# Transformer block with adaptive norms, two gated attention branches and MLP

A Trainium2 kernel in Tile, and a series of changes to it. Each change is traced through the code, then its result is given.

The kernel splits fp32 operands into F32R high and low parts and forms most products from three matmuls, as in `mm3`. During attention the tensor queue is kept in code order by `tc.manual_schedule`, while Tile orders the other engines and grants slots. Projection, gate and branch units are Python generators that `fill` advances one step at a time between the score, transpose and value matmuls, and `after` queues small follow-up jobs a fixed number of steps later. Every eighth step `fill` also advances `ada_rows`, which loads modulation weights, accumulates them on VectorE and hands the sum to `ada_spread` for four matmuls. PSUM banks are shared by the tags `f`, `s`, `t` and `v`, and long-lived SBUF tensors such as the `hT` parts sit in the pool `big` under tags that later stages take over.

## The inputs

The reference program's inputs, by name, type and shape:

~~~text
x: float32 [1, 512, 1024]
c: float32 [1, 1024]
w_ada: float32 [1, 1024, 6144]
b_ada: float32 [1, 6144]
norm1_g: float32 [1, 1024]
w_in: float32 [1, 1024, 4352]
swa_sinks: float32 [1, 8]
diff_lambda: float32 [1, 4, 64]
diff_subln_g: float32 [1, 128]
w_branch_swa: float32 [1, 512, 1024]
w_branch_diff: float32 [1, 512, 1024]
w_out: float32 [1, 1024, 1024]
norm2_g: float32 [1, 1024]
w_up: float32 [1, 1024, 5632]
conv_w: float32 [1, 3, 2816]
conv_b: float32 [1, 2816]
w_down: float32 [1, 2816, 1024]
final_g: float32 [1024]
~~~

## The kernel

This version passes the check below. Parts that the changes do not touch are left out, as marked.

~~~python
from contextlib import ExitStack
import concourse.bass as bass
import concourse.tile as tile
from concourse import mybir
from concourse.masks import make_identity
from concourse._compat import with_exitstack
F32 = mybir.dt.float32
F32R = mybir.dt.float32r
AF = mybir.ActivationFunctionType
ALU = mybir.AluOpType
PSUM = bass.MemoryType.PSUM
P = 128
D = 1024
S = 512
KT = D // P
NT = S // P
DFF = 2816
FT = DFF // P
EPS = 1e-6
NEG = -1e30
LAM_INIT = 0.2
SWA_PAIRS = 4
DIFF_HEADS = 4
WB = 3
HP = 100000
ST = 6
ADA_LAG = 1
ADA_EVERY = 8
ADA_EASY = 20
ADA_START = 4
V_LAG = 13
STAT_LAG = 10
NORM_LAG = 16
SWA_FILL = (2, 2, 5, 2, 2, 2, 2, 3)
DIFF_FILL = (3, 2, 4, 2)
WARM = 14
GROUPS = ((0,), (1,), (2,), (3,), (4,), (5,), (6,), (7,))
AC_CUT = 7
MOD_AT = 2
COL_KA = 512
COL_VA = 640
COL_QD = 768
COL_KD = 1280
COL_VD = 1792
COL_GA = 2304
COL_GD = 3328
# ... lines 47 to 69 left out
):
# ... lines 71 to 73 left out
    def pool(name, bufs=1, space=None, stack=ctx):
        kw = {} if space is None else {"space": space}
        return stack.enter_context(tc.tile_pool(name=name, bufs=bufs, reuse_waits="tile", **kw))
# ... lines 77 to 80 left out
    def bank(tag, bufs, shape, name, dt=F32):
        return ps.tile(shape, dt, tag=tag, bufs=bufs, name=name)
    def fbank(name):
        return bank("f", 2, [P, S], name)
    def sbank(name, shape=(P, S)):
        return bank("s", 3, list(shape), name)
    def tbank(name, shape=(P, S)):
        return bank("t", 2, list(shape), name)
    def vbank(name):
        return bank("v", 1, [P, S], name)
    def raw_tile(shape, name):
        return wp.tile(shape, F32, tag="raw", bufs=4, name=name)
    def split_pair(raw, shape, name):
        hi = wp.tile(shape, F32R, tag="whi", bufs=WB, name=name + "_h")
        lo = wp.tile(shape, F32R, tag="wlo", bufs=WB, name=name + "_l")
        split(hi, lo, raw)
        return hi, lo
    def split(hi, lo, src):
        nc.scalar.copy(hi, src)
        nc.vector.tensor_sub(lo, src, hi.bitcast(F32))
    def mm3(o, lh, ll, rh, rl, start, stop):
        nc.tensor.matmul(o, lh, rh, start=start, stop=False)
        nc.tensor.matmul(o, lh, rl, start=False, stop=False)
        nc.tensor.matmul(o, ll, rh, start=False, stop=stop)
    def mm3_rows(groups):
        for a, b, start, stop in ((0, 0, True, False), (0, 1, False, False), (1, 0, False, True)):
            for o, lhs, rhs in groups:
                nc.tensor.matmul(o, lhs[a], rhs[b], start=start, stop=stop)
    ident = cpool.tile([P, P], F32, name="ident")
    make_identity(nc, ident)
    ones = cpool.tile([P, P], F32, name="ones")
    nc.gpsimd.memset(ones, 1.0)
    warm = cpool.tile([P, 1], F32, name="warm")
    nc.vector.memset(warm, 0.0)
    nc.scalar.activation(warm, warm, AF.Exp)
    mhalf = cpool.tile([P, 4], F32, name="mhalf")
    nc.gpsimd.memset(mhalf, -0.5)
    qsc = cpool.tile([P, 4], F32, name="qsc")
# ... lines 119 to 121 left out
    dsw = cpool.tile([P, 256], F32, name="dsw")
# ... lines 123 to 125 left out
    ddf = cpool.tile([P, 512], F32, name="ddf")
    nc.gpsimd.iota(ddf, [[1, 512]], base=-384, channel_multiplier=-1, allow_small_or_imprecise_dtypes=True)
    nc.gpsimd.affine_select(ddf, ddf, [[-1, 512]], ALU.is_ge, NEG, base=384, channel_multiplier=1)
    crow8 = cpool.tile([8, P], F32, name="crow8")
    nc.sync.dma_start(crow8, c.rearrange("o (a p) -> (o a) p", p=P))
    NR = 16 + 8 + 1
    rows = cpool.tile([NR, P], F32, name="rows")
# ... lines 133 to 135 left out
    crow = cpool.tile([88, P], F32, name="crow")
    sink = cpool.tile([P, 8], F32, name="sink")
    lamv = cpool.tile([P, 4, 64], F32, name="lamv")
    pc8 = tbank("pc8", (P, 8))
    nc.tensor.transpose(pc8, crow8, ident[:8, :8])
    def rstd_start(ssq, n, d, wpool, plus=None):
        ms = wpool.tile([P, n], F32, tag="rs_a", bufs=3, name="ms")
# ... lines 143 to 146 left out
        r0 = wpool.tile([P, n], F32, tag="rs_c", bufs=3, name="r0")
        nc.gpsimd.tensor_tensor(r0, ms, mhalf[:, :n], ALU.pow)
        return ms, r0
    def rstd_end(dst, ms, r0, n, wpool):
        t = wpool.tile([P, n], F32, tag="rs_b", bufs=3, name="rt")
# ... lines 152 to 157 left out
    def rstd_m2(dst, ssq, n, d, wpool, plus=None):
        rstd_end(dst, *rstd_start(ssq, n, d, wpool, plus), n, wpool)
    def parts_of(n):
        a = big.tile([P, 6, S], F32R, tag=f"h{n}A", name=f"hT{n}A")
        b = big.tile([P, 2, S], F32R, tag=f"h{n}B", name=f"hT{n}B")
        return [a[:, k] for k in range(6)] + [b[:, k] for k in range(2)]
# ... lines 164 to 166 left out
    xn = pp.tile([P, NT, D], F32, name="xn")
    groups = GROUPS
    adaw, w0 = {}, {}
    def load_ada(g):
        k, m = g[0], len(g)
        aw = pp.tile([P, 2, KT, m * P], F32, tag="adaw", bufs=2, name=f"adaw{k}")
# ... lines 173 to 193 left out
    DONE = (0, 4, 2, 5, 1, 3)
# ... lines 195 to 197 left out
    cs = cpool.tile([P, 8], F32, name="cs")
# ... lines 199 to 204 left out
    cols = cpool.tile([P, NR], F32, name="cols")
# ... lines 206 to 211 left out
    def ac_ops(gi, lo, hi):
        g = groups[gi]
        if lo == 0:
            ac[gi] = [pp.tile([P, 2, len(g) * P], F32, tag=f"ac{b}", bufs=2, name=f"ac{gi}_{b}") for b in range(2)]
# ... lines 216 to 234 left out
    def finish_mod(gi, pas):
        for k, pa in zip(groups[gi], pas):
            m = pp.tile([P, 16], F32, tag="mod", bufs=3, name=f"mod{k}")
# ... lines 238 to 252 left out
    def split_hi(k):
        pl, nb = (wp, WB) if k % 2 == 0 else (pp, 2)
        wh = pl.tile([P, 768], F32R, tag="whi", bufs=nb, name=f"w0h{k}")
        wl = pl.tile([P, 768], F32R, tag="wlo", bufs=nb, name=f"w0l{k}")
# ... lines 257 to 268 left out
    def h_turn(k):
        pts[k] = tbank(f"xt{k}")
        for t in range(NT):
            nc.tensor.transpose(pts[k][:, t * P : (t + 1) * P], xn[:, t, k * P : (k + 1) * P], ident)
    def h_tile(k):
        hf = pp.tile([P, S], F32, tag="hf", bufs=2, name=f"hf{k}")
        for dst in (hTh[k], hf):
            nc.scalar.activation(dst, pts[k], AF.Identity, bias=mods[k][:, 1:2], scale=mods[k][:, 0:1])
        hfs[k] = hf
    def h_low(k):
        nc.vector.tensor_sub(hTl[k], hfs[k], hTh[k].bitcast(F32))
    def mm_k(k, part):
# ... lines 281 to 284 left out
        for i in DONE:
            for p in (1, 2) if last and part else (part,):
                lhs, rhs = ((wh, hTh), (wl, hTh), (wh, hTl))[p]
                nc.tensor.matmul(
                    acc6[i], lhs[:, i * P : (i + 1) * P], rhs[k], start=k == 0 and p == 0, stop=last and p == 2
                )
    def keep_warm(n):
        for i in range(n):
            nc.tensor.matmul(acc6[5][:, :P], ident, ones, start=True, stop=True)
    keep_warm(WARM)
    ac_ops(0, 0, KT)
    rst = pp.tile([P, NT], F32, name="rst")
    half = [None] * NT
    def stat(t):
        sq = pp.tile([P, D], F32, tag="sq", bufs=1, name=f"sq{t}")
        ss = pp.tile([P, 1], F32, tag="ss", bufs=4, name=f"ss{t}")
        nc.scalar.activation(sq, xn[:, t], AF.Square, accum_out=ss)
        half[t] = rstd_start(ss, 1, D, pp)
    HEAD = 256
    def normalise(t):
        rstd_end(rst[:, t : t + 1], *half[t], 1, pp)
        nc.vector.tensor_scalar_mul(xn[:, t, :HEAD], xn[:, t, :HEAD], rst[:, t : t + 1])
    pts[0] = tbank("xt0")
    def turn(t):
        nc.tensor.transpose(pts[0][:, t * P : (t + 1) * P], xn[:, t, 0:P], ident)
# ... lines 310 to 323 left out
    def scale_x(t):
        nc.scalar.activation(xn[:, t, HEAD:], xn[:, t, HEAD:], AF.Copy, scale=rst[:, t : t + 1])
    for gi, g in enumerate(groups):
        nxt = groups[gi + 1] if gi + 1 < len(groups) else ()
        for k in nxt:
            split_hi(k)
        if gi == 0:
            for t in range(NT):
                scale_x(t)
        if nxt:
            ac_ops(gi + 1, 0, AC_CUT)
        h_low(g[0])
        if nxt:
            ac_ops(gi + 1, AC_CUT, KT)
        for k in g:
            if k == g[0] and len(nxt) == 1:
                h_turn(nxt[0])
            for part in range(3):
                if part == MOD_AT and k == g[-1] and nxt:
                    pas = reduce_mod(gi + 1)
                    split_lo(nxt[0], 0)
                    finish_mod(gi + 1, pas)
                    split_lo(nxt[0], 1)
                    for n in nxt[1:]:
                        split_lo(n, 0)
                        split_lo(n, 1)
                    for n in nxt:
                        if len(nxt) > 1:
                            h_turn(n)
                        h_tile(n)
                mm_k(k, part)
            if k == g[0]:
                for n in g[1:]:
                    h_low(n)
    man.close()
    p1.close()
    at = ExitStack()
    ap = pool("att", stack=at)
    qa = big.tile([P, 4, 2, S], F32R, tag="qa", name="qa")
    ka = big.tile([P, 2, S], F32R, tag="kvA", name="ka")
    va = big.tile([P, 4, P], F32, tag="kvB", name="va")
    outa = [big.tile([P, 4, S], F32R, tag=f"out{g}", name=f"outa{g}") for g in "hl"]
    def evac(hi, lo, src, scale=None):
        if scale is None:
            nc.scalar.copy(hi, src)
            nc.vector.tensor_sub(lo, src, hi.bitcast(F32))
        else:
            nc.scalar.activation(hi, src, AF.Copy, scale=scale)
            nc.vector.scalar_tensor_tensor(lo, src, scale, hi.bitcast(F32), ALU.mult, ALU.subtract)
    def evac_q(i):
        evac(qa[:, i, 0], qa[:, i, 1], acc6[i], qsc[:, i : i + 1])
# ... lines 375 to 377 left out
    vT = ap.tile([P, S], F32, tag="tmp", bufs=2, name="vaT")
    nc.scalar.copy(vT, acc6[5])
    evac_q(1)
    def turn_va():
        pv = tbank("pva")
        for t in range(NT):
            nc.tensor.transpose(pv[:, t * P : (t + 1) * P], vT[:, t * P : (t + 1) * P], ident)
        nc.scalar.copy(va, pv.rearrange("p (t d) -> p t d", t=NT))
    pcv = tbank("pcv", (P, 88))
    nc.tensor.transpose(pcv, crow, ident[:88, :88])
    cv = cpool.tile([P, P], F32, name="cv")
    nc.vector.tensor_copy(cv[:, :88], pcv)
    lp = cpool.tile([P, 2, 64], F32, name="lp")
    ls = cpool.tile([P, 2], F32, name="ls")
    nlam = cpool.tile([P, 1], F32, name="nlam")
    nc.vector.tensor_mul(lp, lamv[:, 0:4:2], lamv[:, 1:4:2])
    nc.vector.reduce_sum(ls, lp, axis=mybir.AxisListType.X)
    nc.scalar.activation(ls, ls, AF.Exp)
    nc.vector.tensor_sub(nlam, ls[:, 1:2], ls[:, 0:1])
    nc.vector.tensor_scalar_add(nlam, nlam, -LAM_INIT)
    nsink = cpool.tile([P, 8], F32, name="nsink")
    nc.vector.tensor_scalar_mul(nsink, sink, -1.0)
    def load_cols(src, col, name):
        r = raw_tile([P, KT, P], name)
        nc.sync.dma_start(r, src[:, col : col + P].rearrange("(a p) n -> p a n", p=P))
        return split_pair(r, [P, KT, P], name)
    def proj(o, wts, rh, rl, sl=slice(0, S)):
        wh, wl = wts
        for k in range(KT):
            mm3(o[:, sl], wh[:, k], wl[:, k], rh[:, k, sl], rl[:, k, sl], k == 0, k == KT - 1)
    man = ExitStack()
    man.enter_context(tc.manual_schedule(engines={nc.tensor.engine}))
    units, loaded, later = [], [], []
    current, tick = [], [0]
    def prefetch():
        while units and len(loaded) < 2:
            load, run = units.pop(0)
            loaded.append((load(), run))
    def fill(n):
        for _ in range(n):
            if not current:
                prefetch()
                if loaded:
                    wts, run = loaded.pop(0)
                    current.append(run(wts))
                    if tick[0]:
                        prefetch()
            if tick[0] == 7:
                prefetch()
            if current:
                try:
                    next(current[0])
                except StopIteration:
                    current.clear()
            for e in list(later):
                e[0] -= 1
                if e[0] <= 0:
                    later.remove(e)
                    e[1]()
            tick[0] += 1
            if tick[0] >= ADA_START and tick[0] % ADA_EVERY == 0:
                next(ada, None)
    def after(n, fn):
        later.append([n, fn])
    def steps(o, wts, rhs, nk, k0=0, cl=slice(0, P)):
        wh, wl = wts
        for k in range(nk):
            mm3(o, wh[:, k, cl], wl[:, k, cl], rhs[0][k0 + k], rhs[1][k0 + k], k == 0, k == nk - 1)
            if k < nk - 1:
                yield
# ... lines 448 to 450 left out
    def swa_scores(i, blocks):
        if 0 in blocks:
            c = pairs[i] = Pair()
            c.mx, c.nm, c.lsum, c.es = (
                ap.tile([P, 2, NT], F32, tag=t, bufs=2, name=f"{t}{i}") for t in ("mx", "nm", "lsum", "es")
            )
            c.sb = [ap.tile([P, 2, P], F32, tag="st0", bufs=2, name=f"st{i}_0")]
            c.sb += [ap.tile([P, 2, 256], F32, tag="st", bufs=ST, name=f"st{i}_{n}") for n in range(1, NT)]
# ... lines 459 to 477 left out
        for n in blocks:
            w = P if n == 0 else 2 * P
            for j in range(2):
                with tc.high_priority(offset=HP):
                    c.last = nc.vector.tensor_tensor_reduce(
                        c.sb[n][:, j, :w], sps[n // 2, j][:, n % 2, :w], dsw[:, 256 - w : 256], 1.0, -3e38, ALU.add, ALU.max,
                        c.mx[:, j, n : n + 1],
                    )
    def swa_softmax(i):
        with tc.high_priority(offset=HP):
            c = pairs[i]
            for j in range(2):
                h = i + 4 * j
                slope = 2.0 ** -(h + 1)
                nc.vector.tensor_scalar(c.nm[:, j], c.mx[:, j], -slope, nsink[:, h : h + 1], ALU.mult, ALU.min)
                nc.scalar.activation(c.es[:, j], c.nm[:, j], AF.Exp, bias=sink[:, h : h + 1])
                for n in range(NT):
                    w = P if n == 0 else 2 * P
                    nc.scalar.activation(
                        c.sb[n][:, j, :w], c.sb[n][:, j, :w], AF.Exp, bias=c.nm[:, j, n : n + 1], scale=slope,
                        accum_out=c.lsum[:, j, n : n + 1],
                    )
                nc.vector.tensor_add(c.lsum[:, j], c.lsum[:, j], c.es[:, j])
                nc.vector.reciprocal(c.lsum[:, j], c.lsum[:, j])
                for n in range(NT):
                    w = P if n == 0 else 2 * P
                    nc.vector.tensor_scalar_mul(c.sb[n][:, j, :w], c.sb[n][:, j, :w], c.lsum[:, j, n : n + 1])
    def swa_transpose(i, j):
        c = pairs[i]
        pt = ap.tile([P, 1024], F32, tag="aTh" if j == 0 else "aTl", bufs=2, name=f"pT{i}_{j}")
        for b in range(2):
            wb = 512 if b == 0 else 384
            tp = tbank(f"tp{i}_{j}_{b}")
            for m in range(wb // P):
                kb, n = 2 * b + m // 2, 2 * b + m // 2 + m % 2
                off = (kb - max(0, n - 1)) * P
                nc.tensor.transpose(tp[:, m * P : (m + 1) * P], c.sb[n][:, j, off : off + P], ident)
            with tc.high_priority(offset=HP):
                c.copied = nc.scalar.copy(pt[:, b * 512 : b * 512 + wb], tp[:, :wb])
        c.pT.append(pt)
    def swa_values(i):
        o = vbank(f"oa{i}")
        for kb in (0, 2, 1, 3):
            w = P if kb == 3 else 2 * P
            for j in range(2):
# ... lines 523 to 527 left out
                )
        with tc.high_priority(offset=HP):
            evac(outa[0][:, i], outa[1][:, i], o)
    heads = {}
    def add_head(h):
        def q(wts):
            t = heads[h] = ap.tile([P, 6, S], F32R, tag="qkv", bufs=2, name=f"qkv{h}")
# ... lines 535 to 537 left out
        def k(wts):
            t = heads[h]
            o = fbank(f"pk{h}")
            yield from steps(o, wts, hT, KT)
            evac(t[:, 2], t[:, 3], o)
        def v(wts):
            t = heads[h]
            o = fbank(f"pw{h}")
            yield from steps(o, wts, hT, KT)
            vT = ap.tile([P, S], F32, tag="tmp", bufs=2, name=f"vT{h}")
            with tc.high_priority(offset=HP):
                nc.scalar.copy(vT, o)
            def turn():
                pv = tbank(f"pv{h}")
                for m in range(NT):
                    nc.tensor.transpose(pv[:, m * P : (m + 1) * P], vT[:, m * P : (m + 1) * P], ident)
                evac(t[:, 4], t[:, 5], pv)
            after(V_LAG, turn)
        for run, col in ((q, COL_QD), (k, COL_KD), (v, COL_VD)):
            units.append((lambda col=col: load_cols(win, col + h * P, f"w{col}_{h}"), run))
    AW = 384
    def diff_scores(*ss):
        ops = []
        for s in ss:
            h, n = divmod(s, NT)
            t = heads[h]
            w = (n + 1) * P
            if n == 0:
                firsts[h] = [sbank(f"sd{h}_{m}", (P, 2, 256)) for m in range(2)]
            sps = [
                firsts[h][m][:, n, :w] if n < 2 else (vbank if n + m == 4 else sbank)(f"sd{h}_{n}_{m}")[:, :w]
                for m in range(2)
            ]
            mm3_rows([
                (
                    sps[m],
                    [t[64 * m : 64 * m + 64, b, n * P : (n + 1) * P] for b in range(2)],
                    [t[64 * m : 64 * m + 64, 2 + b, :w] for b in range(2)],
                )
                for m in range(2)
            ])
            ops.append((s, sps, w))
        for s, sps, w in ops:
            h, n = divmod(s, NT)
            mx = ap.tile([P, 2], F32, tag="dmx", bufs=3, name=f"dmx{h}_{n}")
            pm = []
            for m in range(2):
                st = ap.tile([P, w], F32, tag="st", bufs=ST, name=f"sd{h}_{n}_{m}")
                with tc.high_priority(offset=HP):
                    nc.vector.tensor_tensor_reduce(
                        st, sps[m], ddf[:, 512 - w : 512], 1.0, -3e38, ALU.add, ALU.max, mx[:, m : m + 1]
                    )
                pm.append(st)
            scored[s] = mx, pm
    def diff_softmax(s):
        with tc.high_priority(offset=HP):
            h, n = divmod(s, NT)
            slope = 2.0 ** (-2 * (h + 1))
            mx, pm = scored[s]
            lsum = ap.tile([P, 2], F32, tag="dls", bufs=3, name=f"dls{h}_{n}")
            nc.vector.tensor_scalar_mul(mx, mx, -slope)
            for m in range(2):
                nc.scalar.activation(
                    pm[m], pm[m], AF.Exp, bias=mx[:, m : m + 1], scale=slope, accum_out=lsum[:, m : m + 1]
                )
            nc.vector.reciprocal(lsum, lsum)
            nc.vector.tensor_mul(lsum[:, 1:2], lsum[:, 1:2], nlam)
            nc.vector.tensor_scalar_mul(pm[1], pm[1], lsum[:, 1:2])
            nc.vector.scalar_tensor_tensor(pm[0], pm[0], lsum[:, 0:1], pm[1], ALU.mult, ALU.add)
            probs[s] = pm[0]
    def diff_transpose(s):
        h, n = divmod(s, NT)
        if n == 0:
            aTs[h] = [ap.tile([P, 1664], F32R, tag=g, bufs=2, name=f"{g}{h}") for g in ("aTh", "aTl")]
        tp = tbank(f"td{h}_{n}")
        for k in range(n + 1):
            nc.tensor.transpose(tp[:, k * P : (k + 1) * P], probs[s][:, k * P : (k + 1) * P], ident)
        hi, lo = (a.rearrange("p (b q) -> p b q", q=P)[:, n : 4 * n + 1 : 3] for a in aTs[h])
        with tc.high_priority(offset=HP):
            evac(hi, lo, tp[:, : (n + 1) * P].rearrange("p (k q) -> p k q", q=P))
    def diff_values(h):
        t, (aTh, aTl) = heads[h], aTs[h]
        o = vbank(f"od{h}")
        for k in range(NT):
            q0 = k * P
            mm3(
                o[:, q0:], t[:, 4, k * P : (k + 1) * P], t[:, 5, k * P : (k + 1) * P],
                aTh[:, k * AW + q0 : k * AW + 512], aTl[:, k * AW + q0 : k * AW + 512],
                k == 0, k == NT - 1,
            )
        sq = ap.tile([P, S], F32, tag="tmp", bufs=2, name=f"sq{h}")
        of = ap.tile([P, S], F32, tag="of", bufs=2, name=f"of{h}")
        nc.scalar.activation(sq, o, AF.Square)
        nc.scalar.activation(of, o, AF.Copy, scale=sublnc)
        def stats():
            pss = tbank(f"pss{h}", (P, NT))
            for n in range(NT):
                nc.tensor.matmul(pss[:, n : n + 1], sq[:, n * P : (n + 1) * P], ones[:, 0:1], start=True, stop=True)
            rs = ap.tile([P, NT], F32, tag="drs", bufs=2, name=f"drs{h}")
            rstd_m2(rs, pss, NT, P, ap)
            def spread():
                rb = tbank(f"rb{h}")
                for n in range(NT):
                    nc.tensor.transpose(rb[:, n * P : (n + 1) * P], rs[:, n : n + 1].to_broadcast([P, P]), ident)
                nc.vector.tensor_mul(of, of, rb)
                split(outd[0][:, h], outd[1][:, h], of)
            after(NORM_LAG, spread)
        after(STAT_LAG, stats)
    mod_rows = tc.dram_tile([4, D], F32, name="mod_rows")
    def ada_load(idx, hf, k):
        c0 = (2 + idx) * D + hf * S
        r = raw_tile([P, 2, S], f"ra{idx}{hf}_{k}")
        nc.sync.dma_start(r, wada[k * P : (k + 2) * P, c0 : c0 + S].rearrange("(a p) n -> p a n", p=P))
        return r
    def ada_rows():
        todo = [(idx, hf, k) for idx in range(4) for hf in range(2) for k in range(0, KT, 2)]
        r = ada_load(*todo[0])
        yield
        for (idx, hf, k), job in zip(todo, todo[1:] + [None]):
            nxt = ada_load(*job) if job else None
            if k == 0:
                ac = big.tile([P, S], F32, tag=("sq2", "g2b1")[hf], name=f"arow{idx}{hf}")
            with tc.high_priority(offset=HP // 2) if tick[0] > ADA_EASY else ExitStack():
                for a in range(2):
                    cc = cs[:, k + a : k + a + 1]
                    if k + a == 0:
                        nc.vector.tensor_scalar_mul(ac, r[:, a], cc)
                    else:
                        nc.vector.scalar_tensor_tensor(ac, r[:, a], cc, ac, ALU.mult, ALU.add)
            if k == KT - 2:
                after(ADA_LAG, lambda idx=idx, hf=hf, ac=ac: ada_spread(idx, hf, ac))
            r = nxt
            yield
    def ada_spread(idx, hf, ac):
        pr = tbank(f"pr{idx}{hf}", (P, P))
        for g in range(4):
            gs = slice(32 * g, 32 * g + 32)
            nc.tensor.matmul(
                pr[gs], ones[:, gs], ac[:, g * P : (g + 1) * P], start=True, stop=True, tile_position=(0, 32 * g)
            )
        row = big.tile([P, P], F32, tag="g2b0", name=f"row{idx}{hf}")
        with tc.high_priority(offset=HP):
            nc.scalar.copy(row, pr)
        nc.gpsimd.dma_start(
            mod_rows[idx, hf * S : (hf + 1) * S].rearrange("(g n) -> g n", g=4), row[0:P:32]
        )
    pair_w = {}
    def add_gate_a(j):
        def gate(wts):
            o = fbank(f"pga{j}")
            yield from steps(o, wts, hT, KT)
            nc.scalar.activation(ta[:, j], o, AF.Tanh, scale=0.5)
        def load():
            if j % 2 == 0:
                r = raw_tile([P, 4, 2 * P], f"wba{j}")
                for a in range(2):
                    nc.sync.dma_start(
                        r[64 * a : 64 * a + 64],
                        wba[256 * a : 256 * a + 256, j * P : (j + 2) * P].rearrange("(i p) n -> p i n", p=64),
                    )
                pair_w["a"] = split_pair(r, [P, 4, 2 * P], f"wba{j}")
            return pair_w["a"]
        def branch(wts):
            o = fbank(f"pA{j}")
            rhs = [[outa[b][:, k] for k in range(4)] for b in range(2)]
            yield from steps(o, wts, rhs, 4, cl=slice(j % 2 * P, j % 2 * P + P))
            nc.vector.scalar_tensor_tensor(ta[:, j], ta[:, j], 1.0, o, ALU.add, ALU.mult)
        units.append((lambda: load_cols(win, COL_GA + j * P, f"wga{j}"), gate))
        units.append((load, branch))
    pairs, firsts, scored, probs, aTs = {}, {}, {}, {}, {}
    ada = ada_rows()
    add_head(0)
    add_head(1)
    fill(SWA_FILL[0])
    swa_scores(0, (0, 1))
    with tc.issue_after(pairs[0].last.ins):
        fill(SWA_FILL[1])
        swa_scores(0, (2, 3))
    with tc.issue_after(pairs[0].last.ins):
        swa_softmax(0)
        fill(1)
        evac_q(3)
        turn_va()
        fill(SWA_FILL[2] - 1)
    for i in range(SWA_PAIRS):
        more = i + 1 < SWA_PAIRS
        fill(SWA_FILL[3])
        if more:
            swa_scores(i + 1, range(NT))
        swa_transpose(i, 0)
        fill(SWA_FILL[4])
        swa_transpose(i, 1)
        fill(SWA_FILL[5])
        if more:
            with tc.issue_after(pairs[i].copied.ins):
                swa_softmax(i + 1)
        fill(SWA_FILL[6])
        swa_values(i)
        fill(SWA_FILL[7])
    while units or loaded or current:
        fill(1)
    outd = [big.tile([P, 4, S], F32R, tag=f"kv{x}", name=f"outd{x}") for x in "AB"]
    ta = big.tile([P, KT, S], F32, tag="qa", name="ta")
    for j in range(2):
        add_gate_a(j)
    diff_scores(0, 1)
    diff_softmax(0)
    diff_softmax(1)
    fill(DIFF_FILL[0])
    for s in range(4 * DIFF_HEADS):
        h, n = divmod(s, NT)
        if n == 0 and 0 < h < 3:
            add_head(h + 1)
        elif s == 12:
            add_gate_a(2)
            add_gate_a(3)
        fill(DIFF_FILL[1])
        nxt = (s + 1, s + 2) if n % 2 and s < 15 else ()
        if nxt:
            diff_scores(*nxt)
        fill(DIFF_FILL[2])
        diff_transpose(s)
        for z in nxt:
            diff_softmax(z)
        if n == 0 and h:
            diff_values(h - 1)
            fill(DIFF_FILL[3])
    for j in range(4, KT):
        add_gate_a(j)
    fill(4)
    diff_values(DIFF_HEADS - 1)
    while units or loaded or current:
        fill(1)
    at.close()
    bp = pool("mlp")
    def gpart(i, shape, name, dt=F32):
        return bp.tile(shape, dt, tag=f"gT{i}", name=name)
    mg = [[bp.tile([P, 2, S], F32R, tag="gx", bufs=5, name=f"mg{i}{b}") for b in "hl"] for i in range(2)]
    mg += [[bp.tile([P, 2, S], F32R, tag="gx", bufs=5, name="mg2h"), bp.tile([P, 2, S], F32R, tag="y", name="mg2l")]]
    mg += [[bp.tile([P, 2, S], F32R, tag="fgb", name="mg3h"), gpart(5, [P, 2, S], "mg3l", F32R)]]
# ... lines 778 to 780 left out
    def add_gate_d(j):
        def gate(wts):
            o = fbank(f"pgd{j}")
            yield from steps(o, wts, hT, KT)
            tds[j] = tdall[:, j % 3]
            nc.scalar.activation(tds[j], o, AF.Tanh, scale=0.5)
        units.append((lambda: load_cols(win, COL_GD + j * P, f"wgd{j}"), gate))
    def add_merge(j):
        def load():
            if j % 2 == 0:
                r = raw_tile([P, 4, 2 * P], f"wbd{j}")
                nc.sync.dma_start(r, wbd[:, j * P : (j + 2) * P].rearrange("(i p) n -> p i n", p=P))
                wb = gpart(3, [P, 2, 4, 2 * P], f"wbd{j}", F32R)
# ... lines 794 to 797 left out
        def branch(wts):
# ... lines 799 to 801 left out
            td = tds[j]
            nc.vector.scalar_tensor_tensor(td, td, 1.0, o, ALU.add, ALU.mult)
            nc.vector.tensor_add(td, td, ta[:, j])
            split(mgh[j], mgl[j], td)
# ... lines 806 to 811 left out
    while units or loaded or current or later:
        fill(1)
    for _ in ada:
        fill(1)
    while later:
        fill(1)
    man.close()
    def brow(dst, src):
        nc.gpsimd.dma_start(dst, src.partition_broadcast(P))
    TAIL = 3
# ... lines 822 to 828 left out
    m2 = bp.tile([40, P], F32, name="m2")
# ... lines 830 to 834 left out
    c2 = bp.tile([P, 40], F32, name="c2")
    nc.vector.tensor_copy(c2, pm2)
    nc.vector.tensor_add(c2[:, 0:16], c2[:, 0:16], c2[:, 16:32])
    s2c, a2c = c2[:, 0:8], c2[:, 8:16]
    nc.vector.scalar_tensor_tensor(a2c, a2c, 1.0, c2[:, 32:40], ALU.add, ALU.mult)
    nc.vector.tensor_scalar_mul(a2c, a2c, -0.5)
    x1 = big.tile([P, NT, D], F32, tag="qa", name="x1")
# ... lines 842 to 850 left out
    def load_rows(src, k, name, gate):
        r = raw_tile([P, D], name)
        nc.sync.dma_start(r, src[k * P : (k + 1) * P, :])
        nc.vector.tensor_mul(r, r, gate)
        return split_pair(r, [P, D], name)
# ... lines 856 to 877 left out
    bh = big.tile([P, 3, 4, 256], F32R, tag="hhA", name="bh")
    bl = big.tile([P, 3, 4, 256], F32R, tag="hlA", name="bl")
# ... lines 880 to 882 left out
    def add_and_stat(acc, dst, x, wpool, name):
        ss = []
        for hf in range(2):
            sl = slice(hf * S, (hf + 1) * S)
            nc.vector.tensor_add(dst[:, sl], x[:, sl], acc[hf])
            sq = wpool.tile([P, S], F32, tag="sq2", bufs=1, name=f"sq{name}{hf}")
            s1 = wpool.tile([P, 1], F32, tag="ss2", bufs=8, name=f"ss{name}{hf}")
            nc.scalar.activation(sq, dst[:, sl], AF.Square, accum_out=s1)
            if hf == 0:
                nc.vector.tensor_scalar(s1, s1, 1.0 / D, EPS, ALU.mult, ALU.add)
            ss.append(s1)
        rs = wpool.tile([P, 1], F32, tag="rs2", bufs=4, name=f"rs{name}")
        rstd_m2(rs, ss[1], 1, D, wpool, plus=ss[0])
        return rs
    NPR, H = FT // 2, S // 2
    upw = wup.rearrange("(h a p) n -> p h a n", h=2, a=4)
    def upblock(J, m, h):
        c0 = m * DFF + 2 * J * P
        return upw[:, h, :, c0 : c0 + 2 * P]
    early_w = [
        big.tile([P, 2, 4, 256], F32R, tag=g, name=f"early{i}") for i, g in enumerate(("kvA", "kvB", "outh", "outl"))
    ]
    W, R = {}, {}
    def load_raw(dst, blocks):
        nc.sync.dma_start(dst, upblock(*blocks[0]))
        for blk in blocks[1:]:
            nc.gpsimd.dma_start(dst, upblock(*blk), accum_op=ALU.add)
        return dst
    def gx4(name):
        return bp.tile([P, 4, 256], F32, tag="gx", bufs=5, name=name)
    def load_a(J, h):
        R[J, "a1%d" % (h + 1)] = load_raw(raw_tile([P, 4, 256], f"wa{J}_{h}"), [(J, 0, h)])
    def load_s1(J):
        R[J, "s1"] = load_raw(gx4(f"s1_{J}"), [(J, 1, 0), (J, 1, 1)])
    def load_s3(J):
        R[J, "s3"] = load_raw(gx4(f"s3_{J}"), [(J, 1, 0), (J, 0, 0)])
    def load_a22(J):
        R[J, "a22"] = load_raw(gx4(f"a22_{J}"), [(J, 1, 1)])
    SRC = dict(p1="a11", m5="s1", m6="s1", p2="a12", m7="s3", p3="s1", p4="a22")
    def sum_w(J, name):
        src = R[J, SRC[name]]
        nc.vector.tensor_add(src, src, R[J, "a11" if name == "m6" else "a12"])
    def cast_w(J, name):
        W[J, name] = [
            wp.tile([P, 4, 256], F32R, tag=g, bufs=WB, name=f"{name}_{J}_{g}") for g in ("whi", "wlo")
        ]
        nc.scalar.copy(W[J, name][0], R[J, SRC[name]])
    def low_w(J, name):
        hi, lo = W[J, name]
        nc.vector.tensor_sub(lo, R[J, SRC[name]], hi.bitcast(F32))
# ... lines 933 to 951 left out
    tt = [
        big.tile([P, 2, 4, 256], F32R, tag=g, name=f"t{i + 1}") for i, g in enumerate(("kvA", "kvB", "outh", "outl"))
    ]
    b11, b21 = (big.tile([P, 4, 256], F32, tag=f"h{g}B", name=f"braw{n}") for g, n in (("h", "11"), ("l", "21")))
# ... lines 956 to 959 left out
    T = dict(
# ... lines 961 to 985 left out
    def conv_bias(J, u):
        j = 2 * J + u
        nc.scalar.activation(grow(j), av[J][:, u], AF.Identity, bias=cv[:, 66 + j : 67 + j], scale=cv[:, 44 + j : 45 + j])
    def conv_taps(J, u):
        j, a, cc = 2 * J + u, av[J][:, u], grow(2 * J + u)
        nc.vector.scalar_tensor_tensor(cc[:, 1:], a[:, : S - 1], cv[:, 22 + j : 23 + j], cc[:, 1:], ALU.mult, ALU.add)
        nc.vector.scalar_tensor_tensor(cc[:, 2:], a[:, : S - 2], cv[:, j : j + 1], cc[:, 2:], ALU.mult, ALU.add)
    def conv_gelu(J, u):
        nc.scalar.activation(grow(2 * J + u), grow(2 * J + u), AF.Gelu)
    def conv(J, u):
        conv_bias(J, u)
        conv_taps(J, u)
        conv_gelu(J, u)
    def behind(J, name):
        o = [] if name == "c22" else psum(J, name)
        g2 = g22[:, J % 2] if name in ("m5", "m7", "c22") else None
        if name == "p1":
            av[J] = big.tile([P, 2, S], F32, tag=("hhB", "hlB")[J % 2], name=f"a{J}")
        a = av[J]
        lo, hi = slice(0, H), slice(H, S)
        for u in range(2):
            cc = grow(2 * J + u)
            if name == "p1":
                nc.scalar.copy(a[:, u, lo], o[u])
            elif name == "m5":
                nc.scalar.copy(g2[:, u], o[u])
            elif name == "m6":
                nc.scalar.copy(a[:, u, hi], o[u])
            elif name == "p2":
                nc.vector.tensor_add(a[:, u, lo], a[:, u, lo], o[u])
            elif name == "m7":
                nc.vector.scalar_tensor_tensor(g2[:, u], g2[:, u], -1.0, o[u], ALU.mult, ALU.subtract)
            elif name == "p3":
                nc.vector.tensor_add(a[:, u, hi], a[:, u, hi], o[u])
            elif name == "p4":
                nc.vector.scalar_tensor_tensor(cc[:, lo], o[u], -1.0, cc[:, lo], ALU.mult, ALU.mult)
            elif name == "c22":
                nc.vector.tensor_mul(cc[:, hi], cc[:, hi], g2[:, u])
# ... lines 1024 to 1036 left out
    def add_x(t, hf):
        sl = slice(hf * S, (hf + 1) * S)
        nc.vector.tensor_add(x1[:, t, sl], x1[:, t, sl], oacc[t][hf])
    def square2(t, hfs=(0, 1)):
        for hf in hfs:
            sq = big.tile([P, S], F32, tag="sq2", name=f"sqo{t}{hf}")
            ssq[t, hf] = bp.tile([P, 1], F32, tag="ss2", bufs=8, name=f"sso{t}{hf}")
            nc.scalar.activation(sq, x1[:, t, hf * S : (hf + 1) * S], AF.Square, accum_out=ssq[t, hf])
    def norm_a(t):
        nc.vector.tensor_scalar(ssq[t, 0], ssq[t, 0], 1.0 / D, EPS, ALU.mult, ALU.add)
        r2[t] = rstd_start(ssq[t, 1], 1, D, bp, plus=ssq[t, 0])
    def norm_b(t):
        rs = bp.tile([P, 1], F32, tag="rs2", bufs=4, name=f"rso{t}")
        rstd_end(rs, *r2[t], 1, bp)
        xns[t] = xnp[t // 2][:, t % 2]
        return rs
    def norm_c(t, rs):
        nc.vector.tensor_scalar_mul(xns[t], x1[:, t], rs)
    def norm_halves(t, rs):
        nc.vector.tensor_scalar_mul(xns[t][:, :S], x1[:, t, :S], rs)
        nc.scalar.activation(xns[t][:, S:], x1[:, t, S:], AF.Copy, scale=rs)
# ... lines 1058 to 1071 left out
    def ks(g):
        return slice(2 * (g % 2), 2 * (g % 2) + 2)
# ... lines 1074 to 1084 left out
    def hi_t(i, src, q=slice(0, 4)):
        nc.scalar.copy(tt[i][:, 0, q], src[:, q])
    def lo_t(i, src, q=slice(0, 4)):
        nc.vector.tensor_sub(tt[i][:, 1, q], src[:, q], tt[i][:, 0, q].bitcast(F32))
# ... lines 1089 to 1095 left out
    def hi_early(i):
        nc.scalar.copy(W[1, f"p{i}"][0], R[1, f"a1{i}"])
    def lo_early(i, q):
        hi, lo = W[1, f"p{i}"]
        V.tensor_sub(lo[:, q], R[1, f"a1{i}"][:, q], hi[:, q].bitcast(F32))
# ... lines 1101 to 1167 left out
    def grow(j):
        return gT[j // 4][:, j % 4]
    g2b = [big.tile([P, S], F32, tag=f"g2b{hf}", name=f"g2b{hf}") for hf in range(2)]
    fgb = bp.tile([P, D], F32, tag="fgb", name="fgbr")
    pairs2 = bp.tile([P, 2 * S], F32, tag="y", name="pairs2")
# ... lines 1173 to 1294 left out
    for i, (J, name) in enumerate(slots):
# ... lines 1296 to 1309 left out
        if i == 20:
            g2bias = bp.tile([P, D], F32, tag="gx", bufs=5, name="g2bias")
# ... lines 1312 to 1328 left out
    cbuf = [big.tile([P, 2048], F32, tag=g, name=f"chain_{g}") for g in ("kvA", "kvB", "outh", "outl")]
# ... lines 1330 to 1333 left out
    s2 = big.tile([P, NPR, H], F32, tag="hhA", name="s2")
    s4 = big.tile([P, NPR, H], F32, tag="hlA", name="s4")
    second = {g: big.tile([P, 2, S], F32, tag=t, name=f"b22_{g}") for g, t in enumerate(("hhB", "hlB"))}
# ... lines 1337 to 1339 left out
    def wblock(g, a, hf):
        return wd4[:, grp[g][0] : grp[g][1], a, hf * S : (hf + 1) * S]
    def ablock(g, a, hf):
        return gT4[g][:, :, a, hf * H : (hf + 1) * H]
    def streamed(g):
        r = raw_tile([P, grp[g][1] - grp[g][0], S], f"b21_{g}")
        nc.sync.dma_start(r, wblock(g, 1, 0))
        return r
    def seconds(g):
        if g not in second:
            second[g] = raw_tile([P, grp[g][1] - grp[g][0], S], f"b22_{g}")
        nc.sync.dma_start(second[g], wblock(g, 1, 1))
        return second[g]
    def thirds(g):
        return second[g]
    for g in range(len(grp)):
        nc.sync.dma_start(chain[g], wblock(g, 0, 0))
    def chained(g):
        return chain[g]
    def add_s2(g):
        nc.vector.tensor_add(s2[:, grp[g][0] : grp[g][1]], ablock(g, 0, 1), ablock(g, 0, 0))
    def add_s4(g):
        sl = slice(*grp[g])
        nc.vector.tensor_sub(s4[:, sl], s2[:, sl], ablock(g, 1, 0))
    def add_s3(g):
        nc.vector.tensor_sub(ablock(g, 0, 1), s2[:, slice(*grp[g])], ablock(g, 1, 1))
# ... lines 1366 to 1376 left out
    def square(t, hf):
        sq = big.tile([P, S], F32, tag="sq2", name=f"sqd{t}{hf}")
        s1 = bp.tile([P, 1], F32, tag="ss2", bufs=8, name=f"ssd{t}{hf}")
        nc.scalar.activation(sq, x1[:, t, hf * S : (hf + 1) * S], AF.Square, accum_out=s1)
        parts[t, hf] = s1
    def stat_start(t):
        a, b = parts[t, 0], parts[t, 1]
        nc.vector.tensor_scalar(a, a, 1.0 / D, EPS, ALU.mult, ALU.add)
        parts[t] = rstd_start(b, 1, D, bp, plus=a)
    def stat_end(t):
        rs = bp.tile([P, 1], F32, tag="rs2", bufs=4, name=f"rsd{t}")
        rstd_end(rs, *parts[t], 1, bp)
        return rs
    def res(t, hf):
        return x1[:, t, hf * S : (hf + 1) * S]
    def gate(hf):
        return g2b[hf]
    def after_pass(name):
        V = nc.vector
# ... lines 1396 to 1408 left out
        elif name == "m7":
# ... lines 1410 to 1413 left out
            for u in two:
                def add(u=u):
                    V.tensor_add(res(2 + u, 1), res(2 + u, 1), e2[:, u])
                    square(2 + u, 1)
                yield add
            for u in two:
                def gain(u=u):
                    V.tensor_mul(e2[:, u], res(2 + u, 1), fgb[:, S:])
                    stat_start(u)
                yield gain
        elif name == "p3":
# ... lines 1425 to 1428 left out
            for u in two:
                def add(u=u):
                    V.tensor_add(res(u, 1), res(u, 1), e[:, u])
                    square(u, 1)
# ... lines 1433 to 1435 left out
        elif name == "p2":
            for u in two:
                yield lambda u=u: V.tensor_mul(m1[:, u], dX[u], gate(0))
            for u in two:
                def add(u=u):
                    V.tensor_add(res(u, 0), res(u, 0), m1[:, u])
                    square(u, 0)
# ... lines 1443 to 1445 left out
    def last_mul(u, sl=slice(0, S)):
        nc.vector.tensor_mul(m1[:, u, sl], dW[u][:, sl], gate(0)[:, sl])
    def last_add(u, sl=slice(0, S)):
        nc.vector.tensor_add(res(2 + u, 0)[:, sl], res(2 + u, 0)[:, sl], m1[:, u, sl])
        sq = big.tile([P, S], F32, tag="sq2", name=f"sqe{u}_{sl.start}")
        s1 = bp.tile([P, 1], F32, tag="ss2", bufs=8, name=f"sse{u}_{sl.start}")
        nc.scalar.activation(sq[:, sl], res(2 + u, 0)[:, sl], AF.Square, accum_out=s1)
        return s1
    def last_gain(u, sl=slice(0, S)):
        nc.vector.tensor_mul(m1[:, u, sl], res(2 + u, 0)[:, sl], fgb[:, sl])
    def partial(s1, plus=EPS):
        nc.vector.tensor_scalar(s1, s1, 1.0 / D, plus, ALU.mult, ALU.add)
        return s1
    def last_scale(u, rs):
        nc.vector.tensor_scalar_mul(res(2 + u, 0), m1[:, u], rs)
        nc.sync.dma_start(od[(2 + u) * P : (3 + u) * P, :S], res(2 + u, 0))
    def last_scale2(u, rs, q):
        nc.scalar.activation(res(2 + u, 1), e2[:, u], AF.Copy, scale=rs)
        q.dma_start(od[(2 + u) * P : (3 + u) * P, S:], res(2 + u, 1))
    def last_rows(todo):
# ... lines 1466 to 1486 left out
        rs0 = bp.tile([P, 1], F32, tag="rs2", bufs=4, name="rse0")
# ... lines 1488 to 1495 left out
        rs1 = bp.tile([P, 1], F32, tag="rs2", bufs=4, name="rse1")
# ... lines 1497 to 1501 left out
    def prepare(i, g):
# ... lines 1503 to 1505 left out
        wh = wp.tile([P, n, S], F32R, tag="whi", bufs=WB, name=f"{name}wh{g}")
        wl = wp.tile([P, n, S], F32R, tag="wlo", bufs=WB, name=f"{name}wl{g}")
        ax = bp.tile([P, 2, n, H], F32R, tag="gx", bufs=5, name=f"{name}a{g}")
# ... lines 1509 to 1529 left out
    NG = len(grp)
    HOLD = 3
    EACH = {3: (0, 2, 2, 2, 1, 1), 4: (0, 0, 1, 1, 2, 2), 5: (0, 0, 2, 2, 2, 2), 6: (0, 0, 2, 2, 2, 2)}
# ... lines 1533 to 1549 left out
_INS = [
# ... lines 1551 to 1553 left out
_OUTS = [((1, 512, 1024), "float32")]
def kernel(**inputs):
# ... lines 1556 to 1560 left out
    for name in _INS:
        a = _np.ascontiguousarray(inputs[name])
        arrays[f"in_{name}_dram"] = a
        args.append(nc.dram_tensor(f"in_{name}_dram", a.shape, mybir.dt.from_np(a.dtype), kind="ExternalInput").ap())
    for i, (shape, dtype) in enumerate(_OUTS):
        dt = mybir.dt.from_np(_np.dtype(dtype))
        args.append(nc.dram_tensor(f"out_{i}_dram", shape, dt, kind="ExternalOutput").ap())
# ... lines 1568 to 1572 left out
~~~

## The check

Each version is built for the chip and then run in the instruction-level simulator with its race detector on. The run must end, and the outputs must be finite and agree with the reference within bounds. A version can fail by a data race (a PSUM bank conflict among them), a semaphore race, a deadlock, NaN or inf, wrong values, a read of memory that it has not written, or a refusal by the build. The simulator fills memory that was never written with NaN and refuses most reads of bytes that still belong to an earlier tile. Tile gives a tile its slot at its first write; tiles of one tag take their slots in the order in which the code first writes them, while other ready work may be reordered; a deadlock over slots is found when the kernel is built.

## Change 1, to the kernel above

~~~diff
--- before.py
+++ after.py
@@ -545,8 +545,7 @@
             o = fbank(f"pw{h}")
             yield from steps(o, wts, hT, KT)
             vT = ap.tile([P, S], F32, tag="tmp", bufs=2, name=f"vT{h}")
-            with tc.high_priority(offset=HP):
-                nc.scalar.copy(vT, o)
+            nc.scalar.copy(vT, o)
             def turn():
                 pv = tbank(f"pv{h}")
                 for m in range(NT):
~~~

The ScalarE copy of `o` into `vT` in `v` is issued at ordinary priority instead of under `tc.high_priority(offset=HP)`. Two things are to be checked: whether the `f` bank behind `o` is freed without needing a tensor instruction that stands behind its next user, and whether the `tmp` slots pass between `vT` and `sq` only after `turn` and `stats` have read them.

`fbank` has `bufs=2`, so the bank behind `pw{h}` is next wanted by the second unit after `v`. `nc.scalar.copy(vT, o)` needs the 24 matmuls of `steps` (`KT` = 8, three each), which stand before that unit's matmuls on the tensor queue, and a `tmp` slot. Other ready ScalarE work can now go first, but priority adds no dependency, so only the slot could tie the copy to a later matmul.

`tmp` has two slots, first written in the order `vaT`, `vT0`, `vT1`, `sq0`, `vT2`, `sq1`, `vT3`, `sq2`, `sq3`. `vT1` needs `vaT` gone, and `turn_va` reads that in the prologue. `vT2` and `vT3` need the preceding `vT` gone: its `turn` comes within `V_LAG` = 13 steps, while the next head's `k` and `v` alone take 16. Successive calls of `diff_values` inside the loop are 26 steps apart, and `stats` reads `sq` after `STAT_LAG` = 10. Each slot passes on after transposes or matmuls already placed, so the copy completes and the bank is freed.

Verdict: it passes the check.

Result: the version passed the check.

## Change 2, to the kernel above

~~~diff
--- before.py
+++ after.py
@@ -676,8 +676,7 @@
                 pr[gs], ones[:, gs], ac[:, g * P : (g + 1) * P], start=True, stop=True, tile_position=(0, 32 * g)
             )
         row = big.tile([P, P], F32, tag="g2b0", name=f"row{idx}{hf}")
-        with tc.high_priority(offset=HP):
-            nc.scalar.copy(row, pr)
+        nc.scalar.copy(row, pr)
         nc.gpsimd.dma_start(
             mod_rows[idx, hf * S : (hf + 1) * S].rearrange("(g n) -> g n", g=4), row[0:P:32]
         )
~~~

The ScalarE copy of `pr` into `row` in `ada_spread` is issued at ordinary priority instead of under `tc.high_priority(offset=HP)`. Two things are to be checked: whether the `t` bank of `pr` is freed without needing a tensor instruction behind the next `tbank` user, and whether each `row` in `g2b0` is written only after the DMA into `mod_rows` has read the previous one.

`tbank` has `bufs=2`, so the second `t` tile after `pr` may have to wait for `nc.scalar.copy(row, pr)`. That copy reads `pr`, written by four matmuls, one per 32-partition quadrant, printed directly above it. Its other need is the `row` slot in `g2b0`. Neither input comes from a matmul placed behind a later `tbank` user, so ordinary priority delays the copy without tying it to one.

Each `row` is read once, by `nc.gpsimd.dma_start`, which takes `row[0:P:32]`: partitions 0, 32, 64 and 96, 128 elements each, into a 512-element half of `mod_rows[idx]`. The eight (`idx`, `hf`) halves are disjoint, so these DMAs do not overwrite one another. Tile releases a `row` only after its DMA, and the next `row` first writes the slot through its own copy.

A spread needs four chunks, and `ADA_EVERY` = 8 puts consecutive spreads 32 steps apart in the timed phase. The chain runs from matmul to copy to DMA to the next copy, so each copy waits only for matmuls already placed on the tensor queue. Both places hold.

Verdict: it passes the check.

Result: the version passed the check.

## Change 3, on top of change 1

~~~diff
--- before.py
+++ after.py
@@ -645,7 +645,7 @@
     mod_rows = tc.dram_tile([4, D], F32, name="mod_rows")
     def ada_load(idx, hf, k):
         c0 = (2 + idx) * D + hf * S
-        r = raw_tile([P, 2, S], f"ra{idx}{hf}_{k}")
+        r = big.tile([P, 2, S], F32, tag=("hhB", "hlB")[k // 2 % 2], name=f"ra{idx}{hf}_{k}")
         nc.sync.dma_start(r, wada[k * P : (k + 2) * P, c0 : c0 + S].rearrange("(a p) n -> p a n", p=P))
         return r
     def ada_rows():
~~~

The chunks loaded by `ada_load` move from the `raw` slots to `big` tiles that alternate between the tags `hhB` and `hlB`. Two things are to be checked: whether the earlier tiles of `hhB` and `hlB` have their last reads before any tensor instruction that depends on these loads, and whether each chunk is consumed by `ada_rows` before the load that next takes its tag must land.

`parts_of` keeps slices 6 and 7 of the `hT` halves in `big` tiles tagged `h{n}B`, that is `hhB` and `hlB`. Neither those calls nor the new one names `bufs`, and `pool` defaults to one. `steps(o, wts, hT, KT)` reads these slices in `k` and `v`, and in the `gate` of `add_gate_a` and `add_gate_d`, so both slots stay held until the last gate matmul of the merge phase.

`ada_rows` advances at ticks 8, 16, 24, 32 and 40. The last consumes `k` = 6 and queues `ada_spread`, which step 41 places; the sliding-window phase has 9 + 4 × 11 = 53 steps. On the manually ordered tensor queue those matmuls precede every later `hT` read. They need `ac`, `ac` needs the chunks, the first chunk's DMA needs `hhB` and the second's `hlB`, and both wait for gate matmuls behind the spread. The circle is closed.

Among the chunks the alternation is good: a tag's previous chunk is read one iteration before its next load. The build stops in deadlock at the first two loads.

Verdict: it deadlocks.

Result: the version deadlocked.

~~~text
DeadlockException: Deadlock detected!
Tile ra00_0_821 (needed by I-822, InstDMACopy from kernel.py::649) is waiting for a slot of tag 'hhB' of pool 'big' (bufs=1); all of that tag's slots are held by hThB_113.
Tile ra00_2_948 (needed by I-949, InstDMACopy from kernel.py::649) is waiting for a slot of tag 'hlB' of pool 'big' (bufs=1); all of that tag's slots are held by hTlB_115.
Tile wga1_h_1416 (needed by I-1418, InstTensorCopy from kernel.py::99) is waiting for a slot of tag 'whi' of pool 'w' (bufs=3); all of that tag's slots are held by w1792_1_h_1071, wba0_h_1410, wga0_h_1403.
Tile w768_3_1895 (needed by I-1896, InstDMACopy from kernel.py::402) is waiting for a slot of tag 'raw' of pool 'w' (bufs=4); all of that tag's slots are held by w1280_2_1644, w1792_2_1650, w768_2_1638, wga1_1414.
[cut]
~~~

## Change 4, to the kernel above

~~~diff
--- before.py
+++ after.py
@@ -589,22 +589,28 @@
                     )
                 pm.append(st)
             scored[s] = mx, pm
-    def diff_softmax(s):
+    def diff_softmax(*ss):
         with tc.high_priority(offset=HP):
-            h, n = divmod(s, NT)
-            slope = 2.0 ** (-2 * (h + 1))
-            mx, pm = scored[s]
-            lsum = ap.tile([P, 2], F32, tag="dls", bufs=3, name=f"dls{h}_{n}")
-            nc.vector.tensor_scalar_mul(mx, mx, -slope)
-            for m in range(2):
-                nc.scalar.activation(
-                    pm[m], pm[m], AF.Exp, bias=mx[:, m : m + 1], scale=slope, accum_out=lsum[:, m : m + 1]
-                )
-            nc.vector.reciprocal(lsum, lsum)
-            nc.vector.tensor_mul(lsum[:, 1:2], lsum[:, 1:2], nlam)
-            nc.vector.tensor_scalar_mul(pm[1], pm[1], lsum[:, 1:2])
-            nc.vector.scalar_tensor_tensor(pm[0], pm[0], lsum[:, 0:1], pm[1], ALU.mult, ALU.add)
-            probs[s] = pm[0]
+            for s in ss:
+                nc.vector.tensor_scalar_mul(scored[s][0], scored[s][0], -(2.0 ** (-2 * (s // NT + 1))))
+            behind = ExitStack()
+            for s in ss:
+                h, n = divmod(s, NT)
+                slope = 2.0 ** (-2 * (h + 1))
+                mx, pm = scored[s]
+                lsum = ap.tile([P, 2], F32, tag="dls", bufs=3, name=f"dls{h}_{n}")
+                for m in range(2):
+                    exp = nc.scalar.activation(
+                        pm[m], pm[m], AF.Exp, bias=mx[:, m : m + 1], scale=slope, accum_out=lsum[:, m : m + 1]
+                    )
+                nc.vector.reciprocal(lsum, lsum)
+                nc.vector.tensor_mul(lsum[:, 1:2], lsum[:, 1:2], nlam)
+                nc.vector.tensor_scalar_mul(pm[1], pm[1], lsum[:, 1:2])
+                last = nc.vector.scalar_tensor_tensor(pm[0], pm[0], lsum[:, 0:1], pm[1], ALU.mult, ALU.add)
+                probs[s] = pm[0]
+                behind.enter_context(tc.issue_after(exp.ins))
+                behind.enter_context(tc.issue_after(last.ins))
+            behind.close()
     def diff_transpose(s):
         h, n = divmod(s, NT)
         if n == 0:
@@ -741,8 +747,7 @@
     for j in range(2):
         add_gate_a(j)
     diff_scores(0, 1)
-    diff_softmax(0)
-    diff_softmax(1)
+    diff_softmax(0, 1)
     fill(DIFF_FILL[0])
     for s in range(4 * DIFF_HEADS):
         h, n = divmod(s, NT)
@@ -757,8 +762,7 @@
             diff_scores(*nxt)
         fill(DIFF_FILL[2])
         diff_transpose(s)
-        for z in nxt:
-            diff_softmax(z)
+        diff_softmax(*nxt)
         if n == 0 and h:
             diff_values(h - 1)
             fill(DIFF_FILL[3])
~~~

`diff_softmax` now takes several blocks, scales all their `mx` tiles first, and uses `tc.issue_after` to queue each block's instructions behind the previous block's last `Exp` and last VectorE operation. Two things are to be checked: whether each `mx` is complete and scaled exactly once before `Exp` reads it, and whether the added edges form no cycle with the `st` and `dls` slot releases.

`diff_scores` fills both columns of `mx` with two `tensor_tensor_reduce` instructions. The new first loop multiplies `scored[s][0]` by `-(2.0 ** (-2 * (s // NT + 1)))`, the former `-slope`, before any `Exp` is traced. The calls are (0, 1), then `nxt` = (2, 3) to (14, 15); an empty `nxt` runs neither loop. All 16 blocks are scaled once, and Tile orders each `Exp` after the write of its `bias`.

`tc.issue_after(exp.ins)` binds only ScalarE instructions and `tc.issue_after(last.ins)` only VectorE ones. Within a pair the second block's two `Exp` go behind the first block's second `Exp`, and its four VectorE operations behind the first's `last`. `behind.close()` ends all of these contexts before anything else is traced.

The `st` tiles were already written in `diff_scores`, so the softmax asks only for a `dls` slot. With `bufs=3`, block `s` waits for block `s - 3`, whose `last` is its final reader. The first block of a pair waits for nothing in the second, so edges and releases all point to earlier blocks and no cycle forms.

Verdict: it passes the check.

Result: the version passed the check.

## Change 5, to the kernel above

~~~diff
--- before.py
+++ after.py
@@ -646,7 +646,7 @@
     mod_rows = tc.dram_tile([4, D], F32, name="mod_rows")
     def ada_load(idx, hf, k):
         c0 = (2 + idx) * D + hf * S
-        r = raw_tile([P, 2, S], f"ra{idx}{hf}_{k}")
+        r = big.tile([P, 2, S], F32, tag=("hhB", "hlB")[k // 2 % 2], name=f"ra{idx}{hf}_{k}")
         nc.sync.dma_start(r, wada[k * P : (k + 2) * P, c0 : c0 + S].rearrange("(a p) n -> p a n", p=P))
         return r
     def ada_rows():
~~~

`ada_load` takes its tiles from `big` under the alternating tags `hhB` and `hlB` instead of from `raw_tile`. Two things are to be checked: whether the load reusing a tag waits only for `ada_rows` reads that can already run, and whether the `hT` parts kept under those tags are no longer read by tensor instructions ordered after an `ada_spread` that needs the loads.

`ada_rows` loads job i + 1 and then reads job i's chunk with two VectorE operations. `k // 2 % 2` alternates over `k` = 0, 2, 4, 6, so job i + 1's tag last held job i − 1's chunk, whose reads were traced an iteration earlier. Between chunks the reuse holds; the first chunk of each tag instead follows an `hT` part.

Those parts come from `parts_of`: slices 6 and 7, tags `hhB` and `hlB`, with no `bufs` named and a default of one. `steps(o, wts, hT, KT)` still reads them for `add_head(2)`, `add_head(3)`, every `add_gate_a` and every `add_gate_d`. The chunk of `k` = 6 is consumed at tick 40, and with `ADA_LAG` = 1 `ada_spread` is placed in step 41 of the sliding-window phase's 53.

The tensor queue is in code order. The spread waits for `ac`, `ac` for the loads, the loads for the slots under `hhB` and `hlB`, and those slots for `hT` matmuls that stand behind the spread. None can move, so the build finds a deadlock.

Verdict: it deadlocks.

Result: the version deadlocked.

~~~text
DeadlockException: Deadlock detected!
Tile ra00_0_821 (needed by I-822, InstDMACopy from kernel.py::650) is waiting for a slot of tag 'hhB' of pool 'big' (bufs=1); all of that tag's slots are held by hThB_113.
Tile ra00_2_948 (needed by I-949, InstDMACopy from kernel.py::650) is waiting for a slot of tag 'hlB' of pool 'big' (bufs=1); all of that tag's slots are held by hTlB_115.
Tile wga1_h_1416 (needed by I-1418, InstTensorCopy from kernel.py::99) is waiting for a slot of tag 'whi' of pool 'w' (bufs=3); all of that tag's slots are held by w1792_1_h_1071, wba0_h_1410, wga0_h_1403.
Tile w768_3_1895 (needed by I-1896, InstDMACopy from kernel.py::402) is waiting for a slot of tag 'raw' of pool 'w' (bufs=4); all of that tag's slots are held by w1280_2_1644, w1792_2_1650, w768_2_1638, wga1_1414.
[cut]
~~~
